# A change to a kernel

A Trainium2 kernel in raw Bass. Each change is traced through the code before it is run; then its result is given, and at the end why.

## The inputs

From the reference program:

~~~python
D_MODEL = 1024
BATCH = 1
SEQ = 512
DEPTH = 2
DA_HEADS = 4
DA_QK = 64
DA_V = 2 * DA_QK
DA_WIDTH = DA_HEADS * DA_V
ROPE_DIM = DA_QK // 4
ROPE_THETA = 500000.0
Q_BLOCK = 128
SC_WIDTH = 256
SC_CONV = 3
S5_WIDTH = 256
S5_GROUP = 16
S5_GROUPS = S5_WIDTH // S5_GROUP
S5_STATE = 64
M2_HEADS = 4
M2_HEAD_DIM = 64
M2_WIDTH = M2_HEADS * M2_HEAD_DIM
M2_GROUPS = 2
M2_STATE = 128
M2_CONV = 4
M2_CHUNK = 128
M2_XBC = M2_WIDTH + 2 * M2_GROUPS * M2_STATE
D_MIX = DA_WIDTH + SC_WIDTH + S5_WIDTH + M2_WIDTH
OFF_Q = 0
OFF_K = OFF_Q + DA_WIDTH
OFF_V = OFF_K + DA_WIDTH
OFF_SC = OFF_V + DA_WIDTH
OFF_S5 = OFF_SC + 3 * SC_WIDTH
OFF_M2Z = OFF_S5 + S5_WIDTH
OFF_M2XBC = OFF_M2Z + M2_WIDTH
OFF_M2DT = OFF_M2XBC + M2_XBC
D_PROJ = OFF_M2DT + M2_HEADS
D_FF = 2816
FFN_CONV = 3
EPS = 1e-6
kernel_name = "hybrid_parallel_heads_diffattn_shortconv_s5_ssd"
~~~

The reference program's inputs, by name, type and shape:

~~~text
x: float32 [1, 512, 1024]
ln1_g: float32 [2, 1024]
w_in: float32 [2, 1024, 3588]
qk_norm_g: float32 [2, 2, 64]
da_lambda: float32 [2, 4, 64]
subln_g: float32 [2, 128]
sc_conv_w: float32 [2, 3, 256]
s5_lam_re: float32 [2, 16, 64]
s5_lam_im: float32 [2, 16, 64]
s5_log_dt: float32 [2, 16]
s5_b_re: float32 [2, 16, 64, 16]
s5_b_im: float32 [2, 16, 64, 16]
s5_c_re: float32 [2, 16, 16, 64]
s5_c_im: float32 [2, 16, 16, 64]
s5_d: float32 [2, 256]
s5_w_glu: float32 [2, 256, 256]
s5_b_glu: float32 [2, 256]
m2_conv_w: float32 [2, 4, 768]
m2_conv_b: float32 [2, 768]
m2_dt_bias: float32 [2, 4]
m2_a_log: float32 [2, 4]
m2_d: float32 [2, 4]
m2_norm_g: float32 [2, 256]
w_out: float32 [2, 1280, 1024]
ln2_g: float32 [2, 1024]
ffn_w_gate: float32 [2, 1024, 2816]
ffn_w_up: float32 [2, 1024, 2816]
ffn_conv_w: float32 [2, 3, 2816]
ffn_w_down: float32 [2, 2816, 1024]
~~~

## The kernel

This version passes the check below. Parts that the changes do not touch are left out, as marked.

~~~python
from contextlib import ExitStack
import numpy as np
import concourse.bass as bass
from concourse import mybir
F32 = mybir.dt.float32
F32R = mybir.dt.float32r
BF16 = mybir.dt.bfloat16
ALU = mybir.AluOpType
ACT = mybir.ActivationFunctionType
AX = mybir.AxisListType.X
L = 2
D, T, P = 1024, 512, 128
KD = D // P
NQ = T // P
HEADS, QK = 4, 64
ROPE = 16
THETA = 500000.0
SJ, SH = 8, 32
M2H, M2P = 4, 64
FF, FHALF = 22, 11
MIXA, MIXB, MIXC, MIXD = 0, 4, 6, 8
# ... lines 22 to 27 left out
EPS = 1e-6
NIN = 28
FINE, COARSE = 32, 16
NT = FINE + COARSE
NEG = -1e30
INV2PI = float(np.float32(1 / (2 * np.pi)))
ROUND = float(1.5 * 2**23)
C1 = 6.28125
C2 = float(np.float32(np.round((2 * np.pi - C1) * 2**21) / 2**21))
# ... lines 37 to 43 stand in the diff
PARAMS, _o = {}, 0
for _name, _n in [("g1", KD), ("g2", KD), ("qkg", 2), ("subg", 1), ("oneml", 1), ("scw", 6),
                  ("s5d", 2), ("bglu", 2), ("m2w", 24), ("m2b", 6),
                  ("dtb", M2H), ("alog", M2H), ("m2d", 2), ("m2g", 2), ("ffw", 3 * FF), ("wdt", KD * M2H)]:
    PARAMS[_name] = (_o, _n)
# ... lines 49 to 59 stand in the diff
        def sb(name, shape, dt=F32, at=None):
            size = int(np.prod(shape[1:])) * (2 if dt == BF16 else 4)
            size = -(-size // 32) * 32
            off = arena_end[0] if at is None else at
            if at is None:
                arena_end[0] += size
            offsets[name] = off
            return nc.alloc_sbuf_tensor_at(name, list(shape), dt, offset=base + off)
        def sem(name):
            return ctx.enter_context(nc.semaphore(name))
        offsets = {}
# ... lines 71 to 73 left out
        xh = sb("xh", [P, KD, T], F32R)
        xl = sb("xl", [P, KD, T], F32R)
        mh = sb("mh", [P, FHALF, T], F32R)
        ml = sb("ml", [P, FHALF, T], F32R)
        raw = sb("raw", [P, 2, FHALF * P])
        wh = sb("wh", [P, 2, FHALF * P], F32R)
        wl = sb("wl", [P, 2, FHALF * P], F32R)
        qk = sb("qk", [P, 8, T])
# ... lines 82 to 87 left out
        G = sb("G", [P, 6, T])
        rbc = sb("rbc", [P, T])
        ssum = sb("ssum", [P, T])
        sA, sB, sC, sD = [sb(f"s5{n}", [P, T], at=offsets["mh"] + i * T * 4) for i, n in enumerate("abcd")]
        uswap = sb("uswap", [P, 2, T], at=offsets["mh"] + MIXC * T * 4)
        s5im2 = sb("s5i", [P, T], at=offsets["ml"] + MIXC * T * 4)
        sE, rotc, rots, s5t = [sb(f"s5{n}", [P, T], at=offsets["ml"] + i * T * 4) for i, n in enumerate("efgh")]
# ... lines 95 to 112 stand in the diff
        cf = sb("cf", [P, 2, SJ, SH])
        wglu = sb("wglu", [P, 2, 256])
        xds = sb("xds", [P, NQ - 1, M2H, M2P])
        s5im = sb("s5im", [P, T], at=offsets["xds"])
        imag = (s5im, s5im2)
        hst = sb("hst", [P, NQ - 1, M2H, M2P])
        rot = sb("rot", [P, L, 2, SJ, NT])
        rho_all = sb("rho_all", [P, L, SJ])
        permg = sb("permg", [P, 2, P])
        par_all = sb("par_all", [P, L, NPAR])
        cst = sb("cst", [P, NCONST])
        rotary = sb("rotary", [P, 2, T])
        cbf = sb("cbf", [P, 2, P], BF16)
# ... lines 126 to 128 left out
        mlam_all = sb("mlam_all", [P, L])
        soft = sb("soft", [P, 2, 8])
        assert arena_end[0] <= arena_bytes, (arena_end[0], arena_bytes)
        bank = [ctx.enter_context(nc.psum_tensor(f"bank{b}", [P, T], F32)) for b in range(8)]
# ... lines 133 to 139 stand in the diff
        dve_free = [sem(f"dve_free{b}") for b in range(8)]
        act_free = [sem(f"act_free{b}") for b in range(8)]
# ... lines 142 to 148 stand in the diff
        dve_own, pool_own = sem("dve_own"), sem("pool_own")
        par_ready, setup_exp, setup_exp_done, phase_ready, phase_sin = [
            sem(n) for n in ("par_ready", "setup_exp", "setup_exp_done", "phase_ready", "phase_sin")]
        xh_full, sq_full, sq_free, xk_ready, rms_ready = [
            sem(n) for n in ("xh_full", "sq_full", "sq_free", "xk_ready", "rms_ready")]
        wdt_ready, dt_ready, dt_abs, dt_exp, adt_ready = [
            sem(n) for n in ("wdt_ready", "dt_ready", "dt_abs", "dt_exp", "adt_ready")]
        conv_out, xbc_silu, decay_go, decay_exp, z_silu = [
            sem(n) for n in ("conv_out", "xbc_silu", "decay_go", "decay_exp", "z_silu")]
        xbt_ready, logs_ready, m2_exp, mix_ready, mix_read = [
            sem(n) for n in ("xbt_ready", "logs_ready", "m2_exp", "mix_ready", "mix_read")]
        yz_ready, m2sq_ready, m2_rms = sem("yz_ready"), sem("m2sq_ready"), sem("m2_rms")
        tab_full, tab_free, cf_ready, s5_scanned = sem("tab_full"), sem("tab_free"), sem("cf_ready"), sem("s5_scanned")
        u_swapped = sem("u_swapped")
        s5w_ready, s5w_read, s5im_ready, s5x_ready, s5x_read, s5_summed, y_ready, gelu_done, glu_full = [
            sem(n) for n in ("s5w_ready", "s5w_read", "s5im_ready", "s5x_ready", "s5x_read", "s5_summed",
                             "y_ready", "gelu_done", "glu_full")]
        em_full, em_high, mixed_ready = sem("em_full"), sem("em_high"), sem("mixed_ready")
        sqk_ready, qk_rms, qk_done, v_ready = [sem(n) for n in ("sqk_ready", "qk_rms", "qk_done", "v_ready")]
        exp_go, exp_done, probs_ready, probs_turned = [
            sem(n) for n in ("exp_go", "exp_done", "probs_ready", "probs_turned")]
# ... lines 170 to 175 left out
            def nth(s, k=1):
                at[s.num] = at.get(s.num, 0) + k
                return at[s.num]
# ... lines 179 to 194 left out
        UNITS = []
        for _l in range(L):
            UNITS += [(G_FIRST, _l, i) for i in range(2)] + [(G_IN, _l, i) for i in range(NIN - 2)]
            UNITS += [(G_OE, _l, i) for i in range(8)] + [(G_OL, _l, i) for i in range(8)]
            for _h in range(2):
                UNITS += [(G_GU, _l, _h * 2 * FHALF + i) for i in range(2 * FHALF)]
                UNITS += [(G_DN, _l, _h * 8 + i) for i in range(8)]
        COLS = [group[1] for group, _, _ in UNITS]
        def unit_bank(s):
            return s % 4 if 2 <= s <= 9 else s % 2
# ... lines 205 to 226 stand in the diff
            for i in range(KD):
                sp.wait_ge(resid, L * 4 * KD - KD + i + 1)
                sp.dma_start(A["out"][:, i, :], x[:, i, :]).then_inc(out_done, 16)
            sp.wait_ge(out_done, 16 * KD)
        @blk.gpsimd
        def _(pool):
            nth = counter()
            own, owned = chain(pool_own)
            tt = nc.gpsimd.tensor_tensor
            unit = iter(range(len(UNITS)))
            temp_free = []
            def low():
                g = next(unit)
                p, cols = g % 2, COLS[g]
# ... lines 241 to 245 left out
            def table(l, j):
# ... lines 247 to 250 left out
                shape = [P, COARSE, FINE]
                cc, sc = [rot[:, l, i, j, FINE:NT].unsqueeze(2).broadcast_to(shape) for i in range(2)]
# ... lines 253 to 267 left out
            def s5_imaginary(l, j):
                cs, sn = [t[:, :] for t in tab[j % 2]]
                pool.wait_ge(s5w_ready, nth(s5w_ready, 2))
                if j > 1:
                    pool.wait_ge(s5_summed, l * SJ + j - 1)
# ... lines 273 to 276 left out
                pool.wait_ge(s5w_read, l * SJ + j + 1)
                tt(im, im, s5t[:, :], ALU.add).then_inc(s5im_ready, 1)
                temp_free.append((s5im_ready, l * SJ + j + 1))
            def output_matrix(l):
# ... lines 281 to 286 left out
                own(tt(t[1], c_im, f_im, ALU.mult))
                tt(t[2], c_re, f_im, ALU.mult)
                own(tt(t[3], c_im, f_re, ALU.mult))
# ... lines 290 to 300 stand in the diff
                    if s == 11 or s == 15 or s >= 17 and s % 2:
                        s5_imaginary(l, 0 if s == 11 else (s - 13) // 2)
                s5_imaginary(l, SJ - 1)
                for _ in range(16 + 2 * (2 * FHALF + 8)):
                    low()
        @blk.tensor
        def _(pe):
            mm = nc.tensor.matmul
# ... lines 309 to 311 left out
            number = iter(range(len(UNITS)))
            def claim(b, freed, k=1):
                if b in free_at:
                    pe.wait_ge(*free_at[b])
# ... lines 316 to 322 stand in the diff
                pe.wait_ge(wh_full, g + 1)
                claim(b, out)
                parts = [range(K)] if ready is None else [range(K - 1), [K - 1]]
# ... lines 326 to 335 stand in the diff
                        within()
                    if part == 0:
                        pe.wait_ge(wl_full, g + 1)
                    for k in ks:
                        w = mm(bank[b][:, :], wl[:, p, k * P:(k + 1) * P], hi[:, k, :], start=False, stop=(k == K - 1))
                w.then_inc(unit_done, 1)
# ... lines 342 to 348 stand in the diff
            def dt_rows():
                pe.wait_ge(wdt_ready, nth(wdt_ready))
                claim(5, dve_free[5])
# ... lines 352 to 363 left out
            def s5_in(l, j):
                if j == 0:
                    pe.wait_ge(unit_out, unit_out_of(l, 1))
# ... lines 367 to 465 left out
            def scores(n):
# ... lines 467 to 478 left out
                for b in banks:
                    mm(bank[b][:, last], cbf[:, 0, :], cbf[:, 1, :], start=False, stop=True).then_inc(dve_bank[b], 1)
            def turn(n):
# ... lines 482 to 485 left out
                w.then_inc(act_bank[4], 1)
# ... lines 487 to 495 left out
                    w.then_inc(dve_bank[5], 1)
            def head_sum(b):
# ... lines 498 to 510 stand in the diff
                    if s == 11:
                        m2_apply(0)
                for s in range(2, NIN):
                    unit(unit_bank(s), KD, xh, xl, xbc_silu if 2 <= s <= 7 else unit_out,
                         within=lambda: beside(s - 1))
# ... lines 516 to 554 left out
                        s5_in(l, (s - 12) // 2)
                    if s >= 17 and s % 2:
# ... lines 557 to 562 stand in the diff
                pe.wait_ge(s5im_ready, nth(s5im_ready))
                s5_imag(SJ - 1)
# ... lines 565 to 596 left out
        def _(act):
            fn = nc.scalar.activation
# ... lines 599 to 604 stand in the diff
                    p, cols = g % 2, COLS[g]
                    act.wait_ge(raw_full[p], 16 * (g // 2 + 1))
                    if g >= 2:
                        act.wait_ge(wh_free, g - 1)
                    fn(wh[:, p, 0:cols], raw[:, p, 0:cols], ACT.Copy).then_inc(wh_full, 1)
            def norm_tile(l, k, gain, arrived=None):
# ... lines 611 to 621 stand in the diff
                fn(out, bank[b][:, :], ACT.Ln, scale=1.0 / n, bias=eps).then_inc(act_free[b], 1)
                act.wait_ge(act_free[b], logged(act_free[b]))
                fn(out, out, ACT.Exp, scale=-0.5).then_inc(done, 1)
            def ln_exp_tables():
                nc.scalar.preload_act_table_set("natural_log_exp_and_others")
            def rms():
                ln_exp_tables()
                act.wait_ge(act_bank[7], nth(act_bank[7]))
                rsqrt_mean(rbc[:, :], 7, D, rms_ready)
# ... lines 631 to 658 stand in the diff
                    fn(m2buf[h % 2][0], m2buf[h % 2][0], ACT.Exp)
                    fn(m2buf[h % 2][1], bank[4][:, :], ACT.Exp).then_inc(m2_exp, 1)
                def m2_square(i):
                    act.wait_ge(yz_ready, nth(yz_ready))
                    fn(xbc[:, 2 + i, :], xbc[:, i, :], ACT.Square).then_inc(m2sq_ready, 1)
                def qk_square(t):
                    act.wait_ge(unit_out, unit_out_of(l, 16 + t))
                    fn(G[:, 2, :], G[:, t % 2, :], ACT.Square).then_inc(sqk_ready, 1)
                def s5_copy(j):
                    for k, (out, b) in enumerate(((sD, 2), (sB, 3))):
                        act.wait_ge(s5_scanned, nth(s5_scanned))
                        if j and k == 0:
                            act.wait_ge(s5w_read, l * SJ + j)
                        fn(out[:, :], bank[b][:, :], ACT.Copy).then_inc(s5w_ready, 1)
                def gelu(i):
                    act.wait_ge(y_ready, nth(y_ready))
                    fn(u[:, i, :], u[:, i, :], ACT.Gelu_apprx_tanh).then_inc(gelu_done, 1)
                    ln_exp_tables()
                def v_copy(h):
                    act.wait_ge(act_bank[4], nth(act_bank[4]))
                    fn(v[:, :, h * P:(h + 1) * P], bank[4][:, :].rearrange("p (t c) -> p t c", t=NQ),
# ... lines 680 to 685 stand in the diff
                    if 3 <= s <= 8:
                        act.wait_ge(conv_out, nth(conv_out))
                        fn(xbc[:, s - 3, :], bank[unit_bank(s - 1)][:, :], ACT.Silu).then_inc(xbc_silu, 1)
                    if s == 7:
                        act.wait_ge(decay_go, nth(decay_go))
                        fn(s16[:, 6, :], s16[:, 6, :], ACT.Exp)
                        fn(s16[:, 7, :], s16[:, 5, :], ACT.Exp).then_inc(decay_exp, 1)
                    if 8 <= s <= 9:
                        act.wait_ge(unit_out, unit_out_of(l, s))
                        fn(z[:, s - 8, :], z[:, s - 8, :], ACT.Silu).then_inc(z_silu, 1)
# ... lines 696 to 779 left out
                def ffn_tile(i, first):
# ... lines 781 to 783 left out
                    fn(G[:, 1, :], G[:, 0, :], ACT.Silu).then_inc(g_silu, 1)
                    prep()
                    act.wait_ge(h_ready, nth(h_ready))
                    fn(mh[:, i, :], G[:, 3, :], ACT.Copy).then_inc(h_high, 1)
# ... lines 788 to 793 stand in the diff
                if l + 1 < L:
                    for k in range(KD):
                        norm_tile(l + 1, k, "g1")
# ... lines 797 to 800 left out
        def _(dve):
            nth = counter()
            own, owned = chain(dve_own)
            tt, ts, stt = nc.vector.tensor_tensor, nc.vector.tensor_scalar, nc.vector.scalar_tensor_tensor
            copy = nc.vector.tensor_copy
            MUL, ADD, SUB = ALU.mult, ALU.add, ALU.subtract
            outs, sums = counter(), counter()
            freed = counter()
            def flat(ap):
                return ap.rearrange("p a b -> p (a b)")
# ... lines 811 to 820 stand in the diff
            def scaled(out, b):
                dve.wait_ge(unit_done, nth(unit_done))
                tt(out, bank[b][:, :], rbc[:, :], MUL).then_inc(unit_out, 1)
# ... lines 824 to 833 left out
            def taps_in_bank(b, p, weights, bias):
# ... lines 835 to 838 left out
                stt(out, pad[:, p, 5 - n:5 - n + T], weights[0], out, MUL, ADD).then_inc(conv_out, 1)
            def emit_low(tile, buf):
                dve.wait_ge(em_high, nth(em_high))
                tt(ml[:, tile, :], buf, mh[:, tile, :].bitcast(F32), SUB).then_inc(mixed_ready, 1)
            def residual(o, p):
                dve.wait_ge(unit_done, nth(unit_done))
                tt(x[:, o, :], x[:, o, :], bank[p][:, :], ADD).then_inc(resid, 1)
# ... lines 846 to 852 left out
            def parameters(l):
                w = par_of(l, "wdt", 0, KD * M2H)
                copy(flat(wdth[:]), w)
# ... lines 856 to 861 stand in the diff
                dve.wait_ge(dve_bank[5], nth(dve_bank[5]))
                tt(G[0:M2H, 5, :], bank[5][0:M2H, :], rbc[0:M2H, :], MUL).then_inc(dve_free[5], 1)
# ... lines 864 to 866 left out
            def m2_dt(l):
# ... lines 868 to 874 left out
                stt(e, raw_dt, -1.0, a, MUL, ALU.max).then_inc(dt_abs, 1)
# ... lines 876 to 885 left out
            def m2_series():
                sq, q = s16[:, 9, :], small(2)
                dve.wait_ge(dve_own, owned())
# ... lines 889 to 891 left out
            def m2_steps():
                a, s, q = s16[:, 0, :], s16[:, 2, :], small(2)
                by_head = [P, NQ, M2H]
                dve.wait_ge(dve_own, owned())
                after(stt(q, q, 1.0, s, ADD, MUL))
                stt(a, q, 2.0, a, MUL, ADD).then_inc(dve_free[5], 1)
# ... lines 898 to 975 stand in the diff
                dve.wait_ge(tab_full, nth(tab_full))
                dve.wait_ge(dve_bank[2], nth(dve_bank[2]))
                dve.wait_ge(dve_bank[3], nth(dve_bank[3]))
                if l or j:
                    dve.wait_ge(s5x_ready, l * SJ + j)
# ... lines 981 to 983 left out
                dve.wait_ge(dve_own, owned() - 1)
                own(tt(re, re, sn, MUL))
                dve.wait_ge(dve_own, owned() - 1)
                own(tt(im, im, sn, MUL))
                dve.wait_ge(dve_own, owned() - 1)
                own(tt(re, c5, re, SUB))
                dve.wait_ge(dve_own, owned() - 1)
                own(tt(im, a5, im, ADD))
                decay = rho_all[:, l, j:j + 1].broadcast_to([P, T])
                dve.wait_ge(dve_own, owned() - 1)
                nc.vector.tensor_tensor_scan(re, decay, re, 0.0, MUL, ADD).then_inc(s5_scanned, 1)
                dve.wait_ge(dve_own, owned())
                nc.vector.tensor_tensor_scan(im, decay, im, 0.0, MUL, ADD).then_inc(s5_scanned, 1)
# ... lines 997 to 1100 left out
            def combine(l, n):
# ... lines 1102 to 1105 left out
                stt(G[:, 2 * s, 0:w], G[:, 2 * s, 0:w], soft[:, s, 4:5], G[:, 2 * s + 1, 0:w],
                    MUL, ADD).then_inc(probs_ready, 1)
            def head_out(l, h):
# ... lines 1109 to 1111 left out
                copy(ssum[:, :], bank[5][:, :]).then_inc(head_copied, 1)
            def head_emit(l, h):
                dve.wait_ge(onorm_done, nth(onorm_done))
                stt(ssum[:, :], ssum[:, :], par_of(l, "subg"), rbc[:, :], MUL, MUL).then_inc(em_full, 1)
                emit_low(MIXA + h, ssum[:, :])
            def ffn_tile(l, half, i):
                n = scaled(pad[:, 0, 4:4 + T], 0)
                w0 = half * FHALF * 3
                dve.wait_ge(unit_out, n)
                taps(G[:, 0, :], 0, [par_of(l, "ffw", i * 3 + (w0 + k)) for k in range(3)]).then_inc(g_ready, 1)
                n = scaled(G[:, 2, :], 1)
                dve.wait_ge(g_silu, nth(g_silu))
                dve.wait_ge(unit_out, n)
                tt(G[:, 3, :], G[:, 1, :], G[:, 2, :], MUL).then_inc(h_ready, 1)
# ... lines 1126 to 1148 stand in the diff
                    scaled(u[:, i, :], i)
                dt_scaled()
                for s in range(2, NIN):
                    if 2 <= s <= 7:
# ... lines 1153 to 1159 left out
                        dve.wait_ge(unit_out, n)
                        taps_in_bank(unit_bank(s), s % 2, [par_of(l, "m2w", 4 * (s - 2) + k) for k in range(4)],
# ... lines 1162 to 1167 stand in the diff
                        m2_weights()
                        m2_turned(0)
# ... lines 1170 to 1253 left out
                dve.wait_ge(mixed_ready, MIXED * (l + 1))
                finish_x(l, "g2")
# ... lines 1256 to 1267 stand in the diff
                        residual(o, o % 2)
def constants():
    c = np.zeros((P, NCONST), np.float32)
# ... lines 1271 to 1274 left out
    perm, cos, sin = np.zeros((P, P)), np.ones((P, T)), np.zeros((P, T))
    inv = (1.0 / (THETA ** (np.arange(0, ROPE, 2, dtype=np.float32) / ROPE))).astype(np.float32)
    ang = np.arange(T, dtype=np.float32)[:, None] * inv[None, :]
    half = ROPE // 2
    for b in range(2):
        for i in range(half):
            lo, hi = b * QK + i, b * QK + half + i
            perm[hi, lo], perm[lo, hi] = -1, 1
            cos[lo], cos[hi] = np.cos(ang[:, i]), np.cos(ang[:, i])
            sin[lo], sin[hi] = np.sin(ang[:, i]), np.sin(ang[:, i])
# ... lines 1285 to 1291 stand in the diff
        K = w.shape[1] // P if K is None else K
        w = w[:, first_k * P:(first_k + K) * P].reshape(L, K, P, -1, P)
        return np.ascontiguousarray(w.transpose(0, 3, 2, 1, 4)).reshape(L, -1, P, K * P)
# ... lines 1295 to 1305 left out
    par = np.zeros((P, L, NPAR), np.float32)
# ... lines 1307 to 1311 left out
    put("g1", tiled(inp["ln1_g"]))
# ... lines 1313 to 1318 left out
    def states(p):
        return p.reshape(L, SJ, P).transpose(0, 2, 1)
# ... lines 1321 to 1325 left out
    put("alog", inp["m2_a_log"][:, None, :])
    put("m2d", tiled(np.repeat(inp["m2_d"], M2P, axis=1)))
    put("m2g", tiled(inp["m2_norm_g"]))
# ... lines 1329 to 1341 stand in the diff
    for ci, (bn, cn) in enumerate((("s5_b_re", "s5_c_re"), ("s5_b_im", "s5_c_im"))):
        bb = inp[bn].reshape(L, 2, 4, 2, 64, 16)
        cc = inp[cn].reshape(L, SJ, 2, 16, 64)
# ... lines 1345 to 1347 left out
    bmat = bmat.transpose(0, 2, 3, 4, 5, 1, 6, 7).reshape(L, P, 2, 2 * P)
    bmat[:, :, 1] = np.roll(bmat[:, :, 1], P // 2, axis=1)
    bmat = bmat.reshape(L, P, 2 * 2 * P)
# ... lines 1351 to 1357 stand in the diff
    }
def kernel(**inputs):
# ... lines 1360 to 1364 left out
    A = {k[3:]: nc.dram_tensor(k, a.shape, mybir.dt.from_np(a.dtype), kind="ExternalInput").ap()
         for k, a in arrays.items()}
    A["out"] = nc.dram_tensor("out_x", (P, KD, T), F32, kind="ExternalOutput").ap()
# ... lines 1368 to 1370 left out
~~~

## The check

Each version is built for the chip and then run in the instruction-level simulator with its race detector on. The run must end, and the outputs must be finite and agree with the reference within bounds. A version can fail by a data race, a semaphore race, a deadlock, NaN or inf, wrong values, a read of memory that it has not written, or a refusal by the build. The simulator fills memory that was never written with NaN and refuses most reads of bytes that still belong to an earlier tile.

## Change 1, to the kernel above

~~~diff
--- before.py
+++ after.py
@@ -37,7 +37,7 @@
 C3 = float(np.float32(2 * np.pi - C1 - C2))
 PI_CAP = 3.1415925
 CONSTS, _o = {}, 0
-for _name, _n in [("ident", P), ("ones", P), ("tri", P), ("perm", P), ("block", P), ("cap", P), ("eps", 1)]:
+for _name, _n in [("ident", P), ("ones", P), ("tri", P), ("perm", P), ("block", P), ("cap", P)]:
     CONSTS[_name] = slice(_o, _o + _n)
     _o += _n
 NCONST = _o
@@ -49,11 +49,11 @@
     _o += _n
 NPAR = _o
 PRE, _o = {}, 0
-for _name, _n in [("dal", 4 * QK), ("lre", SJ), ("lim", SJ), ("ldt", SJ), ("linit", 1), ("steps", NT),
-                  ("mask", P)]:
+for _name, _n in [("dal", 4 * QK), ("linit", 1), ("mask", P)]:
     PRE[_name] = slice(_o, _o + _n)
     _o += _n
 NPRE = _o
+RATES = L * SJ
 def build(nc, A):
     with ExitStack() as ctx:
         arena_end = [0]
@@ -95,18 +95,27 @@
         ex = [sb(f"ex{i}", [P, T], at=offsets[n] + (FHALF - 1) * T * 4) for i, n in enumerate(("mh", "ml"))]
         tab = [(rotc, rots), (ssum, ex[1])]
         m2buf = [(G[:, 1], G[:, 2]), (G[:, 3], ex[0][:, :])]
-        pre_end = [offsets["mh"]]
+        pre_end = [offsets["ml"] + MIXB * T * 4]
         def early(name, shape, dt=F32):
             t = sb(name, shape, dt, at=pre_end[0])
             pre_end[0] += -(-int(np.prod(shape[1:])) * 4 // 32) * 32
             return t
         pre = early("pre", [P, L, NPRE])
-        ph0, kk0, lo0 = [early(n, [P, L * SJ, NT]) for n in ("phase", "turns", "phase_low")]
         lprod = early("lprod", [P, 2, QK])
         lam2 = early("lam2", [P, L, 2])
-        s8 = early("s8", [P, 16, L, SJ])
-        thh = early("thh", [P, L * SJ], F32R)
-        assert pre_end[0] <= offsets["ml"] + FHALF * T * 4
+        assert pre_end[0] <= offsets["ml"] + MIXC * T * 4
+        pre_end[0] = offsets["ml"] + MIXD * T * 4
+        ones0 = early("ones_first", [P, P])
+        phases = []
+        for l in range(L):
+            pre_end[0] = (offsets["mh"] + MIXB * T * 4, offsets["qk"])[l]
+            phases.append([early(f"{n}{l}", [P, SJ, NT]) for n in ("phase", "turns")])
+            pre_end[0] = (offsets["mh"] + MIXD * T * 4, offsets["qk"] + 2 * T * 4)[l]
+            phases[l].append(early(f"phase_low{l}", [P, SJ, NT]))
+        s8 = sb("s8", [P, 16, L, SJ])
+        thh = sb("thh", [P, L * SJ], F32R)
+        rates = sb("rates", [P, 3 * RATES + NT])
+        eps_all = sb("eps", [P, 1])
         bmat = sb("bmat", [P, 2, 2, P])
         cmat = sb("cmat", [P, L, 2, SJ * SH])
         factors = sb("factors", [P, 2, L, SJ])
@@ -133,7 +142,7 @@
         ident, ones, tri, perm, block1, cap = [
             cst[:, CONSTS[k]] for k in ("ident", "ones", "tri", "perm", "block", "cap")]
         cosT, sinT = rotary[:, 0, :], rotary[:, 1, :]
-        eps = cst[:, CONSTS["eps"]]
+        eps = eps_all[:, :]
         adt = s16[:, 3, :]
         dve_bank = [sem(f"dve_bank{b}") for b in range(8)]
         act_bank = [sem(f"act_bank{b}") for b in range(8)]
@@ -142,7 +151,9 @@
         unit_done, unit_out, resid = sem("unit_done"), sem("unit_out"), sem("resid")
         raw_full = [sem(f"raw_full{p}") for p in range(2)]
         wh_full, wh_free, wl_full = sem("wh_full"), sem("wh_free"), sem("wl_full")
-        x_loaded = [sem("x_loaded_first"), sem("x_loaded_last")]
+        x_loaded = [sem(f"x_loaded{k}") for k in range(KD)]
+        rates_loaded, lam_go, lam_exp, mask_ready = [sem(n) for n in ("rates_loaded", "lam_go", "lam_exp", "mask_ready")]
+        ones_ready, sq_summed = sem("ones_ready"), sem("sq_summed")
         pre_loaded, par_loaded, cst_loaded, late_loaded = [
             sem(n) for n in ("pre_loaded", "par_loaded", "cst_loaded", "late_loaded")]
         mats_full, out_done = sem("mats_full"), sem("out_done")
@@ -205,22 +216,33 @@
         blk = ctx.enter_context(nc.Block())
         @blk.sync
         def _(sp):
-            sp.dma_start(pre[:, :, :], A["pre"]).then_inc(pre_loaded, 16)
-            sp.dma_start(par_all[:, :, :], A["par"]).then_inc(par_loaded, 16)
-            sp.dma_start(cst[:, :], A["cst"]).then_inc(cst_loaded, 16)
-            for i in range(KD):
-                sp.dma_start(x[:, i, :], A["x"][:, i, :]).then_inc(x_loaded[i // (KD // 2)], 16)
-            for g, ((src, cols), l, i) in enumerate(UNITS):
+            def weights(g):
+                (src, cols), l, i = UNITS[g]
                 if g >= 2:
                     sp.wait_ge(wl_full, g - 1)
                 sp.dma_start(raw[:, g % 2, 0:cols], src[l, i]).then_inc(raw_full[g % 2], 16)
-                if g % (len(UNITS) // L) == 1:
+            sp.dma_start(rates[:, :], A["rates"]).then_inc(rates_loaded, 16)
+            sp.dma_start(par_all[:, :, :], A["par"]).then_inc(par_loaded, 16)
+            for i in range(KD):
+                sp.dma_start(x[:, i, :], A["x"][:, i, :]).then_inc(x_loaded[i], 16)
+                if i == 0:
+                    weights(0)
+            weights(1)
+            sp.dma_start(cst[:, :], A["cst"]).then_inc(cst_loaded, 16)
+            sp.dma_start(pre[:, :, :], A["pre"]).then_inc(pre_loaded, 16)
+            for g in range(2, len(UNITS)):
+                weights(g)
+                l, s = divmod(g, len(UNITS) // L)
+                if g == 2:
+                    sp.dma_start(rotary[:, :, :], A["rotary"]).then_inc(late_loaded, 16)
+                    sp.dma_start(cmat[:, :, :, :], A["cmat"]).then_inc(late_loaded, 16)
+                if s == 3:
                     if l:
                         sp.wait_ge(glu_full, 2 * l)
                     for dst, name in ((bmat, "bmat"), (wglu, "wglu")):
                         flat = "p a b c -> p (a b c)" if name != "wglu" else "p a b -> p (a b)"
                         sp.dma_start(dst[:].rearrange(flat), A[name][l]).then_inc(mats_full, 16)
-                if g % (len(UNITS) // L) == 5:
+                if s == 5:
                     sp.wait_ge(unit_out, unit_out_of(l, 1))
                     for to, of in ((0, P // 2), (P // 2, 0)):
                         sp.dma_start(uswap[to:to + P // 2, :, :], u[of:of + P // 2, :, :]).then_inc(u_swapped, 16)
@@ -290,11 +312,14 @@
                 pool.wait_ge(pool_own, owned())
                 tt(cf[:, 0], t[0], t[1], ALU.add)
                 tt(cf[:, 1], t[2], t[3], ALU.subtract).then_inc(cf_ready, 1)
+            nc.gpsimd.memset(ones0[:, :], 1.0)
+            nc.gpsimd.memset(eps_all[:, :], EPS).then_inc(ones_ready, 1)
             for l in range(L):
                 low()
                 for s in range(NIN - 1):
                     low()
                     if s == 3:
+                        pool.wait_ge(late_loaded, 32)
                         output_matrix(l)
                     if s in TABLE_AT:
                         table(l, TABLE_AT.index(s))
@@ -316,7 +341,7 @@
                 if freed is xbc_silu:
                     raised(unit_out)
                 free_at[b] = (freed, raised(freed, k))
-            def unit(b, K, hi, lo, out, ready=None, within=None):
+            def unit(b, K, hi, lo, out, ready=None, within=None, each=None):
                 g = next(number)
                 p = g % 2
                 assert b % 2 == p
@@ -326,10 +351,15 @@
                 for part, ks in enumerate(parts):
                     for k in ks:
                         if ready is not None:
+                            if each is not None:
+                                each(k)
                             pe.wait_ge(ready, nth(ready))
                         mm(bank[b][:, :], wh[:, p, k * P:(k + 1) * P], lo[:, k, :], start=(k == 0), stop=False)
-                    for k in ks:
-                        w = mm(bank[b][:, :], wh[:, p, k * P:(k + 1) * P], hi[:, k, :], start=False, stop=False)
+                        if ready is not None:
+                            w = mm(bank[b][:, :], wh[:, p, k * P:(k + 1) * P], hi[:, k, :], start=False, stop=False)
+                    if ready is None:
+                        for k in ks:
+                            w = mm(bank[b][:, :], wh[:, p, k * P:(k + 1) * P], hi[:, k, :], start=False, stop=False)
                     if ks[-1] == K - 1:
                         w.then_inc(wh_free, 1)
                     if within is not None:
@@ -342,7 +372,15 @@
             def units(n, K, hi, lo, out, ready=None):
                 for i in range(n):
                     unit(i % 2, K, hi, lo, out, ready if i == 0 else None)
+            def first_square(k):
+                if k == 0:
+                    pe.wait_ge(ones_ready, 1)
+                    claim(7, act_free[7])
+                pe.wait_ge(sq_full, nth(sq_full))
+                w = mm(bank[7][:, :], ones0[:, :], G[:, k % 2, :], start=(k == 0), stop=(k == KD - 1))
+                w.then_inc(*((sq_summed, 1) if k < KD - 1 else (act_bank[7], 1)))
             def rms_sum():
+                nth(sq_full, KD)
                 pe.wait_ge(sq_free, nth(sq_free, KD))
                 claim(7, act_free[7])
                 mm(bank[7][:, :], ones, ssum[:, :], start=True, stop=True).then_inc(act_bank[7], 1)
@@ -498,13 +536,17 @@
                 pe.wait_ge(osq_ready, nth(osq_ready))
                 claim(b, head_ln)
                 mm(bank[b][:, :], ones, pad[:, 0, 4:4 + T], start=True, stop=True).then_inc(act_bank[b], 1)
-            pe.wait_ge(par_ready, 1)
             early_hi, early_lo = mh[:, MIXB:MIXED, :], ml[:, MIXB:MIXED, :]
             for l in range(L):
-                unit(0, KD, xh, xl, unit_out, xk_ready)
-                rms_sum()
+                if l == 0:
+                    unit(0, KD, xh, xl, unit_out, xk_ready, each=first_square)
+                else:
+                    unit(0, KD, xh, xl, unit_out, xk_ready)
+                    rms_sum()
                 unit(1, KD, xh, xl, unit_out)
                 dt_rows()
+                if l == 0:
+                    pe.wait_ge(cst_loaded, 16)
                 def beside(s):
                     if s == 6:
                         m2_sums()
@@ -557,6 +599,7 @@
                         s5_out((s - 15) // 2)
                 beside(NIN - 1)
                 pe.wait_ge(qk_done, 8 * (l + 1))
+                pe.wait_ge(mask_ready, 1)
                 scores(0)
                 v_turn(l, 3)
                 s5_out(SJ - 1)
@@ -599,6 +642,8 @@
             nth = counter()
             unit = iter(range(len(UNITS)))
             normed = iter(range(KD * (2 * L)))
+            def flat(ap):
+                return ap.rearrange("p a b -> p (a b)")
             def prep(n=1):
                 for _ in range(n):
                     g = next(unit)
@@ -611,11 +656,14 @@
                 n, p = next(normed), k % 2
                 if arrived is None:
                     act.wait_ge(resid, nth(resid))
-                elif k % (KD // 2) == 0:
-                    act.wait_ge(*arrived[2 * k // KD])
+                else:
+                    act.wait_ge(arrived[k], 16)
                 fn(xh[:, k, :], x[:, k, :], ACT.Copy, scale=par_of(l, gain, k)).then_inc(xh_full, 1)
-                if n >= 2:
-                    act.wait_ge(sq_free, n - 1)
+                if arrived is None:
+                    if n - 1 > KD:
+                        act.wait_ge(sq_free, n - 1 - KD)
+                elif k >= 2:
+                    act.wait_ge(sq_summed, k - 1)
                 fn(G[:, p, :], x[:, k, :], ACT.Square).then_inc(sq_full, 1)
             logged = counter()
             def rsqrt_mean(out, b, n, done):
@@ -631,28 +679,24 @@
             def emit(tile, buf):
                 act.wait_ge(em_full, nth(em_full))
                 fn(mh[:, tile, :], buf, ACT.Copy).then_inc(em_high, 1)
+            ln_exp_tables()
             act.wait_ge(setup_exp, 1)
-            fn(s8[:, 0], s8[:, 0], ACT.Exp)
-            fn(lam2[:, :, :], lam2[:, :, :], ACT.Exp).then_inc(setup_exp_done, 1)
-            act.dma_start(rotary[:, :, :], A["rotary"]).then_inc(late_loaded, 16)
-            act.dma_start(cmat[:, :, :, :], A["cmat"]).then_inc(late_loaded, 16)
-            act.wait_ge(par_ready, 1)
-            x_in = [(x_loaded[i], 8 * KD) for i in range(2)]
-            norm_tile(0, 0, "g1", x_in)
-            prep()
-            norm_tile(0, 1, "g1", x_in)
-            prep()
-            for k in range(2, KD):
-                norm_tile(0, k, "g1", x_in)
-            act.wait_ge(phase_ready, 1)
-            for l in range(L):
-                fn(rot[:, l, 1].rearrange("p a b -> p (a b)"),
-                   ph0[:, l * SJ:(l + 1) * SJ, :].rearrange("p a b -> p (a b)"), ACT.Sin)
-            fn(kk0[:].rearrange("p a b -> p (a b)"), ph0[:].rearrange("p a b -> p (a b)"), ACT.Sin,
-               scale=0.5).then_inc(phase_sin, 1)
+            fn(s8[:, 0], s8[:, 0], ACT.Exp).then_inc(setup_exp_done, 1)
+            act.wait_ge(par_loaded, 16)
+            for k in range(KD):
+                norm_tile(0, k, "g1", x_loaded)
+                if k == 0:
+                    prep()
+            def phase_sines(l):
+                act.wait_ge(phase_ready, l + 1)
+                ph, half = [flat(t[:]) for t in phases[l][0:2]]
+                fn(flat(rot[:, l, 1]), ph, ACT.Sin)
+                fn(half, ph, ACT.Sin, scale=0.5).then_inc(phase_sin, 1)
             for l in range(L):
                 fn(s16[:, 8, 0:M2H], par_of(l, "alog", 0, M2H), ACT.Exp)
                 prep()
+                if l == 0:
+                    phase_sines(0)
                 rms()
                 def m2_head(h):
                     act.wait_ge(logs_ready, nth(logs_ready))
@@ -680,6 +724,9 @@
                        ACT.Copy).then_inc(v_ready, 1)
                 for s in range(1, NIN):
                     prep()
+                    if l == 0 and s == 5:
+                        act.wait_ge(lam_go, 1)
+                        fn(lam2[:, :, :], lam2[:, :, :], ACT.Exp).then_inc(lam_exp, 1)
                     if s == 2:
                         act.wait_ge(dt_abs, nth(dt_abs))
                         fn(s16[:, 1, :], s16[:, 1, :], ACT.Exp, scale=-1.0).then_inc(dt_exp, 1)
@@ -788,6 +835,8 @@
                 for half in range(2):
                     for i in range(FHALF):
                         ffn_tile(i, half == 0 and i == 0)
+                        if half == 0 and i == 7 and l + 1 < L:
+                            phase_sines(l + 1)
                     if half == 0:
                         prep(KD)
                 nth(resid, KD)
@@ -811,10 +860,13 @@
             def after(i):
                 own(i)
                 dve.wait_ge(dve_own, owned())
-            def norm_tile(l, k, gain, summed):
+            def low_tile(l, k, gain):
                 dve.wait_ge(xh_full, nth(xh_full))
                 stt(xl[:, k, :], x[:, k, :], par_of(l, gain, k), xh[:, k, :].bitcast(F32), MUL, SUB).then_inc(xk_ready, 1)
-                dve.wait_ge(sq_full, nth(sq_full))
+                nth(sq_full)
+            def norm_tile(l, k, gain, summed):
+                low_tile(l, k, gain)
+                dve.wait_ge(sq_full, nth(sq_full, 0))
                 if k:
                     dve.wait_ge(sq_free, summed - 1)
                 tt(ssum[:, :], ssum[:, :], G[:, k % 2, :], ADD).then_inc(sq_free, 1)
@@ -856,6 +908,7 @@
                 ts(par_of(l, "subg"), par_of(l, "subg"), par_of(l, "oneml"), None, MUL)
                 after(ts(par_of(l, "qkg"), par_of(l, "qkg"), QK ** -0.5, None, MUL))
                 tt(flat(wdtl[:]), w, flat(wdth[:]).bitcast(F32), SUB).then_inc(wdt_ready, 1)
+            def turn_matrices(l):
                 for i in range(2):
                     ts(permg[:, i, :], perm, par_of(l, "qkg", i), None, MUL)
             def dt_scaled():
@@ -898,78 +951,85 @@
                 dve.wait_ge(dve_free[5], freed(dve_free[5]))
                 stt(adt.rearrange("p (a b) -> p a b", a=NQ), a.rearrange("p (a b) -> p a b", a=NQ), -1.0,
                     s16[:, 8, 0:M2H].unsqueeze(1).broadcast_to(by_head), MUL, MUL).then_inc(adt_ready, 1)
-            def reduced(ph, extra, k):
-                if extra is not None:
-                    after(tt(k, ph, extra, ADD))
-                after(ts(k, ph if extra is None else k, INV2PI, ROUND, MUL, ADD))
-                after(ts(k, k, ROUND, None, SUB))
-                for c in (C1, C2, C3):
-                    after(stt(ph, k, -c, ph, MUL, ADD))
-                if extra is not None:
-                    after(tt(ph, ph, extra, ADD))
-            dt, r, F, _, th, thl, nre, nim, m2, inv, a, b, c, d, k = [s8[:, i] for i in range(15)]
-            lre, lim = pre[:, :, PRE["lre"]], pre[:, :, PRE["lim"]]
-            ph, kk, lo = [flat(t[:]) for t in (ph0, kk0, lo0)]
+            dt, r, F, _, th, thl, nre, nim, m2, inv, a, b, c, d, k8 = [s8[:, i] for i in range(15)]
+            lre, lim, ldt = [rates[:, i * RATES:(i + 1) * RATES].rearrange("p (l j) -> p l j", l=L) for i in range(3)]
             def s5_angles():
-                copy(dt, pre[:, :, PRE["ldt"]])
-                for l in range(L):
-                    dal = pre[:, l, PRE["dal"]].rearrange("p (a b c) -> p a b c", a=2, b=2)
-                    after(tt(lprod[:, :, :], dal[:, :, 0, :], dal[:, :, 1, :], MUL))
-                    w = nc.vector.tensor_reduce(lam2[:, l, :], lprod[:, :, :], AX, ADD)
-                    after(w) if l + 1 < L else w.then_inc(setup_exp, 1)
+                own(copy(dt, ldt))
+                dve.wait_ge(dve_own, owned())
+                copy(dt, dt).then_inc(setup_exp, 1)
                 tt(m2, lre, lre, MUL)
                 after(tt(a, lim, lim, MUL))
                 after(tt(m2, m2, a, ADD))
                 own(nc.vector.reciprocal(inv, m2))
                 dve.wait_ge(setup_exp_done, 1)
-                tt(th, lim, dt, MUL)
                 tt(r, lre, dt, MUL)
+                after(tt(th, lim, dt, MUL))
+                after(ts(k8, th, INV2PI, ROUND, MUL, ADD))
+                after(ts(k8, k8, ROUND, None, SUB))
+                for cc in (C1, C2, C3):
+                    after(stt(th, k8, -cc, th, MUL, ADD))
+                after(copy(thh[:, :], flat(th)))
+                own(tt(flat(thl), flat(th), thh[:, :].bitcast(F32), SUB))
+            def s5_phases(l, part):
+                ph, kk, lo = [flat(t[:]) for t in phases[l]]
+                shape, js = [P, SJ, NT], slice(l * SJ, (l + 1) * SJ)
+                st3 = rates[:, 3 * RATES:3 * RATES + NT].unsqueeze(1).broadcast_to(shape)
+                dve.wait_ge(dve_own, owned())
+                if part == 0:
+                    own(tt(phases[l][0][:], thh[:, js].bitcast(F32).unsqueeze(2).broadcast_to(shape), st3, MUL))
+                if part == 1:
+                    own(tt(phases[l][2][:], flat(thl)[:, js].unsqueeze(2).broadcast_to(shape), st3, MUL))
+                if part == 2:
+                    own(tt(kk, ph, lo, ADD))
+                if part == 3:
+                    own(ts(kk, kk, INV2PI, ROUND, MUL, ADD))
+                if part == 4:
+                    own(ts(kk, kk, ROUND, None, SUB))
+                if 5 <= part <= 7:
+                    own(stt(ph, kk, -(C1, C2, C3)[part - 5], ph, MUL, ADD))
+                if part == 8:
+                    after(tt(ph, ph, lo, ADD))
+                    ts(ph, ph, PI_CAP, -PI_CAP, ALU.min, ALU.max).then_inc(phase_ready, 1)
+            def s5_decay():
+                after(ts(r, r, -100.0, 1.0 / 1024, ALU.max, MUL))
+                after(ts(F, r, 1.0 / 5, 1.0, MUL, ADD))
+                for n in (4, 3, 2):
+                    after(tt(F, F, r, MUL))
+                    after(ts(F, F, 1.0 / n, 1.0, MUL, ADD))
+                after(tt(F, F, r, MUL))
+                for _ in range(10):
+                    after(stt(F, F, 2.0, F, ADD, MUL))
+                own(ts(rho_all[:, :, :], F, 1.0, None, ADD))
+            def s5_values(l):
+                _, kk, lo = phases[l]
+                dve.wait_ge(dve_own, owned())
+                dve.wait_ge(phase_sin, l + 1)
+                after(tt(flat(lo[:]), flat(kk[:]), flat(kk[:]), MUL))
+                after(ts(rot[:, l, 0], lo[:], -2.0, 1.0, MUL, ADD))
+                N, M, A_, B_, C_, D_ = [t[:, l] for t in (nre, nim, a, b, c, d)]
+                tt(N, F[:, l], rot[:, l, 0, :, 1], MUL)
+                after(stt(M, F[:, l], 1.0, rot[:, l, 1, :, 1], ADD, MUL))
+                after(stt(N, lo[:, :, 1], -2.0, N, MUL, ADD))
+                tt(A_, N, lre[:, l], MUL)
+                tt(B_, M, lim[:, l], MUL)
+                tt(C_, M, lre[:, l], MUL)
+                after(tt(D_, N, lim[:, l], MUL))
+                tt(A_, A_, B_, ADD)
+                after(tt(C_, D_, C_, SUB))
+                tt(factors[:, 0, l], A_, inv[:, l], MUL)
+                own(tt(factors[:, 1, l], C_, inv[:, l], MUL))
+            def lambdas():
+                dve.wait_ge(pre_loaded, 16)
+                copy(cbf[:, 1, :], pre[:, 0, PRE["mask"]])
+                for l in range(L):
+                    dal = pre[:, l, PRE["dal"]].rearrange("p (a b c) -> p a b c", a=2, b=2)
+                    after(tt(lprod[:, :, :], dal[:, :, 0, :], dal[:, :, 1, :], MUL))
+                    w = nc.vector.tensor_reduce(lam2[:, l, :], lprod[:, :, :], AX, ADD)
+                    after(w) if l + 1 < L else w.then_inc(lam_go, 1)
+            def lambda_factors():
+                dve.wait_ge(lam_exp, 1)
                 after(tt(mlam_all[:, :], lam2[:, :, 1], lam2[:, :, 0], SUB))
-                after(tt(mlam_all[:, :], mlam_all[:, :], pre[:, :, PRE["linit"]].rearrange("p a b -> p (a b)"), SUB))
-                reduced(th, None, k)
-            def s5_phases():
-                th_flat = th.rearrange("p a b -> p (a b)")
-                thl_flat = thl.rearrange("p a b -> p (a b)")
-                after(copy(thh[:, :], th_flat))
-                after(tt(thl_flat, th_flat, thh[:, :].bitcast(F32), SUB))
-                shape = [P, L * SJ, NT]
-                st3 = pre[:, 0, PRE["steps"]].unsqueeze(1).broadcast_to(shape)
-                tt(ph0[:, :, :], thh[:, :].bitcast(F32).unsqueeze(2).broadcast_to(shape), st3, MUL)
-                after(tt(lo0[:, :, :], thl_flat.unsqueeze(2).broadcast_to(shape), st3, MUL))
-                reduced(ph, lo, kk)
-                ts(ph, ph, PI_CAP, -PI_CAP, ALU.min, ALU.max).then_inc(phase_ready, 1)
-            def s5_decay(part):
-                if part == 0:
-                    after(ts(r, r, -100.0, 1.0 / 1024, ALU.max, MUL))
-                    after(ts(F, r, 1.0 / 5, 1.0, MUL, ADD))
-                    for n in (4, 3, 2):
-                        after(tt(F, F, r, MUL))
-                        after(ts(F, F, 1.0 / n, 1.0, MUL, ADD))
-                    own(tt(F, F, r, MUL))
-                elif part <= 5:
-                    for _ in range(2):
-                        dve.wait_ge(dve_own, owned())
-                        own(stt(F, F, 2.0, F, ADD, MUL))
-            def s5_values():
-                dve.wait_ge(dve_own, owned())
-                ts(rho_all[:, :, :], F, 1.0, None, ADD)
-                after(tt(lo, kk, kk, MUL))
-                lo4 = lo0[:].rearrange("p (l j) n -> p l j n", l=L)
-                for l in range(L):
-                    w = ts(rot[:, l, 0], lo4[:, l], -2.0, 1.0, MUL, ADD)
-                after(w)
-                tt(nre, F, rot[:, :, 0, :, 1], MUL)
-                after(stt(nim, F, 1.0, rot[:, :, 1, :, 1], ADD, MUL))
-                after(stt(nre, lo4[:, :, :, 1], -2.0, nre, MUL, ADD))
-                tt(a, nre, lre, MUL)
-                tt(b, nim, lim, MUL)
-                tt(c, nim, lre, MUL)
-                after(tt(d, nre, lim, MUL))
-                tt(a, a, b, ADD)
-                after(tt(c, d, c, SUB))
-                tt(factors[:, 0], a, inv, MUL)
-                after(tt(factors[:, 1], c, inv, MUL))
-                dve.wait_ge(late_loaded, 32)
+                own(tt(mlam_all[:, :], mlam_all[:, :], pre[:, :, PRE["linit"]].rearrange("p a b -> p (a b)"), SUB))
             a5, c5, e5 = [t[:, :] for t in (sA, sC, sE)]
             def s5_scan(l, j):
                 cs, sn = [t[:, :] for t in tab[j % 2]]
@@ -1126,23 +1186,18 @@
                 dve.wait_ge(h_high, nth(h_high))
                 tt(ml[:, i, :], G[:, 3, :], mh[:, i, :].bitcast(F32), SUB).then_inc(hid_ready, 1)
             own(nc.vector.memset(pad[:, :, :], 0.0))
-            dve.wait_ge(pre_loaded, 16)
+            dve.wait_ge(rates_loaded, 16)
             s5_angles()
-            dve.wait_ge(cst_loaded, 16)
-            copy(cbf[:, 0, :], ident)
-            copy(cbf[:, 1, :], pre[:, 0, PRE["mask"]])
             dve.wait_ge(par_loaded, 16)
             parameters(0)
-            nc.vector.memset(ssum[:, :], 0.0).then_inc(par_ready, 1)
-            dve.wait_ge(par_ready, 1)
             for k in range(KD):
-                if k % (KD // 2) == 0:
-                    dve.wait_ge(x_loaded[2 * k // KD], 8 * KD)
-                norm_tile(0, k, "g1", sums(sq_free))
-                s5_decay(k)
-            s5_phases()
-            dve.wait_ge(phase_sin, 1)
-            s5_values()
+                low_tile(0, k, "g1")
+                if k:
+                    s5_phases(0, k - 1)
+            s5_phases(0, 7)
+            s5_phases(0, 8)
+            s5_decay()
+            s5_values(0)
             for l in range(L):
                 dve.wait_ge(rms_ready, 2 * l + 1)
                 for i in range(2):
@@ -1162,6 +1217,13 @@
                                      par_of(l, "m2b", s - 2))
                     if s == 4:
                         m2_steps()
+                    if l == 0 and s == 3:
+                        dve.wait_ge(cst_loaded, 16)
+                        turn_matrices(0)
+                        copy(cbf[:, 0, :], ident)
+                        lambdas()
+                    if l == 0 and s == 9:
+                        lambda_factors()
                     if s == 6:
                         m2_sums()
                     if s == 7:
@@ -1256,12 +1318,19 @@
                 dve.wait_ge(rms_ready, 2 * l + 2)
                 for i in range(FHALF):
                     ffn_tile(l, 0, i)
+                    if l + 1 < L:
+                        if 1 <= i <= 5:
+                            for part in range(2 * i - 2, min(2 * i, 9)):
+                                s5_phases(l + 1, part)
+                        if i == 8:
+                            s5_values(l + 1)
                 for o in range(KD):
                     residual(o, o % 2)
                 for i in range(FHALF):
                     ffn_tile(l, 1, i)
                 if l + 1 < L:
                     parameters(l + 1)
+                    turn_matrices(l + 1)
                     finish_x(l + 1, "g1")
                 else:
                     for o in range(KD):
@@ -1285,7 +1354,6 @@
     c[:, CONSTS["perm"]] = perm
     c[:, CONSTS["block"]] = r[:, None] // QK == r[None, :] // QK
     c[:, CONSTS["cap"]] = np.where(r[None, :] >= r[:, None], 0.0, NEG)
-    c[:, CONSTS["eps"]] = EPS
     return c, np.stack([cos, sin], axis=1).astype(np.float32)
 def layout(inp):
     def units(w, first_k=0, K=None):
@@ -1329,13 +1397,14 @@
     put("ffw", inp["ffn_conv_w"].reshape(L, 3, FF, P).transpose(0, 3, 2, 1).reshape(L, P, 3 * FF))
     put("wdt", w[:, :, dt:].reshape(L, KD, P, M2H).transpose(0, 2, 1, 3).reshape(L, P, KD * M2H))
     pre = np.zeros((P, L, NPRE), np.float32)
-    pre[:, :, PRE["lre"]] = states(inp["s5_lam_re"]).transpose(1, 0, 2)
-    pre[:, :, PRE["lim"]] = states(inp["s5_lam_im"]).transpose(1, 0, 2)
-    pre[:, :, PRE["ldt"]] = states(np.repeat(inp["s5_log_dt"], 64, axis=1)).transpose(1, 0, 2)
+    rates = np.zeros((P, 3 * RATES + NT), np.float32)
+    rates[:, :RATES] = states(inp["s5_lam_re"]).transpose(1, 0, 2).reshape(P, RATES)
+    rates[:, RATES:2 * RATES] = states(inp["s5_lam_im"]).transpose(1, 0, 2).reshape(P, RATES)
+    rates[:, 2 * RATES:3 * RATES] = states(np.repeat(inp["s5_log_dt"], 64, axis=1)).transpose(1, 0, 2).reshape(P, RATES)
+    rates[:, 3 * RATES:] = np.concatenate([np.arange(FINE), FINE * np.arange(COARSE)])
     pre[:, :, PRE["dal"]] = inp["da_lambda"].reshape(1, L, 4 * QK)
     pre[:, :, PRE["linit"]] = init.reshape(1, L, 1)
     pre[:, :, PRE["mask"]] = np.where(np.arange(P)[None, :] <= np.arange(P)[:, None], 0.0, NEG)[:, None]
-    pre[:, :, PRE["steps"]] = np.concatenate([np.arange(FINE), FINE * np.arange(COARSE)])
     constant, rotary = constants()
     bmat = np.zeros((L, 2, 4, 2, 16, 2, 2, 64), np.float32)
     cmat = np.zeros((L, 2, 64, 2, SJ, 2, 16), np.float32)
@@ -1351,7 +1420,7 @@
     cmat = np.ascontiguousarray(cmat.reshape(L, P, 2, SJ * SH).transpose(1, 0, 2, 3))
     wglu = inp["s5_w_glu"].reshape(L, 2, P, 256).transpose(0, 2, 1, 3).reshape(L, P, 512)
     return {
-        "x": inp["x"].reshape(T, KD, P).transpose(2, 1, 0), "par": par, "pre": pre, "cst": constant, "rotary": rotary,
+        "x": inp["x"].reshape(T, KD, P).transpose(2, 1, 0), "par": par, "pre": pre, "rates": rates, "cst": constant, "rotary": rotary,
         "w_first": w_first, "w_in": np.ascontiguousarray(w_in[:, 2:]),
         "w_oe": units(inp["w_out"], HEADS, KEARLY), "w_ol": units(inp["w_out"], 0, HEADS),
         "w_gu": gu, "w_dn": dn, "bmat": bmat, "cmat": cmat, "wglu": wglu,
~~~

### Trace

1. Hunks in order.
 - Constants: "eps" leaves CONSTS. PRE keeps dal, linit and mask, and RATES = 16 is new.
 - SBUF: `pre`, `lprod`, `lam2` move into ml tiles 4-5 and `ones0` to ml tile 8. Phases go to mh tiles 4-5 and 8 (layer 0) and to qk (layer 1). `s8`, `thh`, `rates`, `eps_all` become permanent.
 - Semaphores: `x_loaded` becomes eight; `rates_loaded`, `lam_go`, `lam_exp`, `mask_ready`, `ones_ready`, `sq_summed` are new.
 - Sync queue: loads are reordered around `weights(g)`; rotary and cmat move here.
 - Pool: memsets of `ones0` and `eps_all`, and a late_loaded wait before `output_matrix`.
 - PE: `unit(..., each)`, `first_square`, new layer-0 start, waits on cst_loaded and mask_ready.
 - ACT: per-tile x waits, one early `prep()`, `phase_sines`, late lambda exponent.
 - DVE: `low_tile`, split `s5_phases`, per-layer `s5_values`, `lambdas`, `lambda_factors`, `turn_matrices`.
 - Host: `rates` array.

2. Layout. One phase array is 8*48*4 = 1536 bytes per partition. phase0 and turns0 take 3072 of the 4096 bytes in mh tiles 4-5, and phase_low0 sits in tile 8. uswap is in mh tiles 6-7 and sA to sD in tiles 0-3, so they are disjoint from these. ones0 needs 512 bytes of ml tile 8; s5im2 is tile 6. `pre` holds 2*385 floats = 3080 bytes; lprod adds 512 and lam2 32, giving 3624 of 4096. The new assert holds. The full arena total cannot be formed.

3. Can PE read x squares or ones too early in layer 0? `first_square(0)` has `pe.wait_ge(ones_ready, 1)`, which Pool raises on the second memset, of eps_all. That wait also precedes ACT's use of eps: ACT's Ln waits on act_bank[7], which the eighth square matmul raises. The G slots alternate k % 2. ACT, for k = 2, waits sq_summed 1, and for k = 7 waits 6; PE raises it for k = 0..6, seven times. Slot reuse is covered at the first, a middle and the last trip.

4. Does `each` disorder the accumulation? For layer 0, ready is xk_ready, so `parts` is range(7) and then [7]. At each k, PE waits the square, runs the bank 7 matmul, waits xk_ready, then does two matmuls into bank 0. These are different banks, and start is set at k == 0 only. The order of lo and hi changes only the summation order. Closed.

5. Do the counters agree after layer 0's first norm no longer raises sq_free? PE's `rms_sum` first uses `nth(sq_free, KD)` = 8 at the next norm, and the eight DVE adds there raise it to 8. ACT waits `n - 1 - KD`; n = 10 gives 1, matching. `nth(sq_full, KD)` in PE keeps its own count, and DVE's `low_tile` advances its count once per tile. They agree.

6. Setup path. DVE waits rates_loaded, raises setup_exp, ACT exponentiates s8[:,0], and DVE waits setup_exp_done. `s5_phases(0, part)` runs with parts 0..6 beside k = 1..7, then 7 and 8; part 8 raises phase_ready to 1. ACT's `phase_sines(0)` waits 1 and raises phase_sin, and `s5_values(0)` waits 1. ACT reaches `phase_sines(0)` after all eight norm tiles and a `prep()` on unit 1, whose raw_full comes from `weights(1)`. No cycle is seen here.

7. Rotary lost DVE's own `dve.wait_ge(late_loaded, 32)`. Pool now waits 32 before `output_matrix`, and DVE meets `tab_full` waits in `s5_scan`. The exact relation with the rotary reads is in lines left out, so no fault can be claimed.

8. The lambda exponent. `lambdas()` at s == 3 in layer 0 waits pre_loaded, computes and raises lam_go; ACT waits it at s == 5 and raises lam_exp; DVE waits that at s == 9. The increments exist for each.

9. Who raises mask_ready? The name is created in this diff, so no omitted old line can mention it. The wait is `pe.wait_ge(mask_ready, 1)`, placed before `scores(0)` in each layer. The mask is written by `copy(cbf[:, 1, :], pre[:, 0, PRE["mask"]])` inside `lambdas`, and that line carries no `.then_inc`. The remaining added lines on DVE, ACT, Pool and sync raise lam_go, lam_exp, ones_ready, phase_ready, phase_sin, rates_loaded, x_loaded and others, but none raises mask_ready. Its value therefore stays 0, and the wait for 1 is never met.

10. What follows on the chip? PE stops after the layer-0 wait on qk_done. `scores(0)`, the last S5 outputs and all later units are not issued, so unit_done stops. DVE and ACT soon wait on PE results, Pool on ACT's next high-part copy, sync on a free weight slot, and out_done is never raised. The skill page on debugging hangs in the Trainium skill names an unsatisfiable semaphore wait as a usual kernel-level hang cause.

11. A second count: the removed ACT start had two `prep()` calls, the new one has one, with the loop's calls unchanged. A working kernel needs one high-part copy per unit, 208 in all, and `prep` takes `next(unit)` without a guard. The new total looks one lower, which would also leave PE waiting on wh_full at the final unit. Some `prep` calls are in lines left out, so this stays secondary; it points the same way.

12. Could a race be met earlier? The phase arrays in mh are overwritten by `emit`, which waits em_full from DVE, after `s5_values(0)`, where DVE waits phase_sin, raised by ACT's last read of phase0, and reads turns0 and phase_low0. ones0 is consumed before act_bank[7] is raised, ahead of rms and every later mixer write. Nothing printed shows an unordered pair before the stop.

13. Weighing: the unraised mask_ready is certain on every schedule and stops layer 0. The possible missing `prep` would come much later. The forecast is a hang at `pe.wait_ge(mask_ready, 1)`.

Verdict before the run: it deadlocks (chance of passing: 3 in 100).

### Result

The version deadlocked.

~~~text
DeadlockException: Deadlock detected!
simulate(): machine quiescent with 20 timeline(s) still parked — deadlock:
  Core 0: PE is stuck at I-2537 (EventSemaphore, just before kernel.py:516): mask_ready (Sem15
~~~

## Trying a fix

Step 9 found it: the cut message parks PE on `mask_ready`, just before kernel.py:516. The mask copy must raise it, since that copy produces the awaited bytes. Step 11's lost `prep()` is the same kind of slip, and the last norm tile restores it.

~~~diff
--- before.py
+++ after.py
@@ -686,5 +686,5 @@
             for k in range(KD):
                 norm_tile(0, k, "g1", x_loaded)
-                if k == 0:
+                if k in (0, KD - 1):
                     prep()
             def phase_sines(l):
@@ -1021,5 +1021,5 @@
             def lambdas():
                 dve.wait_ge(pre_loaded, 16)
-                copy(cbf[:, 1, :], pre[:, 0, PRE["mask"]])
+                copy(cbf[:, 1, :], pre[:, 0, PRE["mask"]]).then_inc(mask_ready, 1)
                 for l in range(L):
                     dal = pre[:, l, PRE["dal"]].rearrange("p (a b c) -> p a b c", a=2, b=2)
~~~

The mask copy follows the identity copy on DVE, so one increment covers both halves of `cbf`, and both layers wait for 1. The second early `prep()` restores two before the layer loop, as in the passing kernel. It needs only `weights(1)`; the next one needs unit 0, which does not wait for the sines. The risk is layer 1, never reached before: its phases in `qk`, and a left-out line that already balances the count. Chance of passing: 76 in 100.

The patched version passed the check.

The pass confirms the increment on the mask copy and, with it, 208 `prep()` calls; the second hunk was not tested alone, and the patched version was not run on a chip. The patch cures both faults, and the only waits that it adds are those inside `prep()`. The second early `prep()` is back, after the last norm tile. "must raise it" is too strong: a later DVE instruction could too, as the memset that raised `par_ready` did before. Nor could a left-out line already balance the count: those lines are the same in the kernel that passed, which needed both early calls.

## Why change 1 failed

A wait for a count needs an increment that the code issues: a semaphore that a change creates can only be raised by a line of that change, or by an older line to which a line of the change hands it. The rule comes from the code. Before the change DVE's memset of `ssum`, after both copies into `cbf`, raised `par_ready`, and PE waited for that at its start. On a chip the wait would not be met either, and the run would time out (not run).

For the second fault the rule is one high-part copy per unit: 104 per layer, 208 in all, and the kernel that passed makes them all. With one call removed PE would wait on `wh_full` at the last unit at the latest (not run).

The trace in hindsight. The forecast was right. Step 9 decided it, by going through the added increments, of which it names only some.

Step 2 is false in one number: "giving 3624 of 4096". `early` rounds each size up to a multiple of 32 bytes, so `pre` takes 3104 rather than 3080, and 3104 + 512 + 32 = 3648. The assert still holds.

Step 11's missing `prep` is real on the count: the patched version has it restored, while the failing run stopped earlier and did not test it. Step 7 rested on left-out lines. The patched version passed without DVE's own wait on `late_loaded`, so the check found no race there.

To carry over. When a change adds a semaphore and a wait on it, find the instruction that increments it. When calls that each consume one unit are regrouped, count them before and after.
